# A change to a kernel

A Trainium2 kernel in Tile. Each change is traced through the code before it is run; then its result is given, and at the end why.

## The inputs

From the reference program:

~~~python
D_MODEL = 1024
BATCH = 1
SEQ = 512
DEPTH = 2
HEAD_DIM = 64
MIX_WIDTH = D_MODEL
ATT_Q_HEADS = (MIX_WIDTH // 2) // HEAD_DIM
ATT_KV_HEADS = 2
ATT_GROUP = ATT_Q_HEADS // ATT_KV_HEADS
ATT_WIDTH = ATT_Q_HEADS * HEAD_DIM
ATT_KV_WIDTH = ATT_KV_HEADS * HEAD_DIM
WINDOW = 128
BLOCK = 128
RWKV_HEADS = (MIX_WIDTH // 4) // HEAD_DIM
RWKV_WIDTH = RWKV_HEADS * HEAD_DIM
DECAY_LORA = 64
ICLR_LORA = 64
GATE_LORA = 128
RWKV_GN_EPS = 64e-5
CONV_WIDTH = MIX_WIDTH - ATT_WIDTH - RWKV_WIDTH
CONV_K = 3
ATT_PROJ_WIDTH = ATT_WIDTH + 2 * ATT_KV_WIDTH
RWKV_SIZES = (RWKV_WIDTH, RWKV_WIDTH, RWKV_WIDTH, DECAY_LORA, ICLR_LORA, GATE_LORA)
RWKV_PROJ_WIDTH = 3 * RWKV_WIDTH + DECAY_LORA + ICLR_LORA + GATE_LORA
CONV_PROJ_WIDTH = 3 * CONV_WIDTH
PROJ_WIDTH = ATT_PROJ_WIDTH + RWKV_PROJ_WIDTH + CONV_PROJ_WIDTH
D_FF = 2816
N_MOD = 9
EPS = 1e-6
GRID_W = 64
CTX_LEN = 256
D_MIX = D_MODEL
MLSTM_HEADS = 4
MLSTM_WIDTH = D_MIX // 2
MLSTM_HD = MLSTM_WIDTH // MLSTM_HEADS
def setup_inputs(seed=0):
    out = dict(first_inputs(seed))
    for name, value in second_inputs(seed + 1).items():
        if name != "x":
            out[name + "_2"] = value
    return out
def setup_inputs(seed=0):
    import zlib
    import numpy as np
    out = dict(_drawn_inputs(seed))
    spreads = {}
    factors = {'att_q_gain': 5.88,
     'att_k_gain': 6.168,
     'att_sinks': 10.823,
     'rwkv_w_w2': 8.0,
     'rwkv_a0': 2.925,
     'rwkv_a_w2': 3.176,
     'rwkv_gn_w': 2.806,
     'rwkv_gn_b': 8.0,
     'g_mlstm_norm_2': 12.375,
     'b_dw_2': 8.0,
     'g_conv_ln_2': 12.567,
     'b_conv_ln_2': 33.431,
     'g_post_mix_2': 2.802,
     'g_pre_mlp_2': 2.76,
     'g_post_mlp_2': 2.88}
    for name, (base, spread) in spreads.items():
        noise = np.random.default_rng([zlib.crc32(name.encode()), seed]).standard_normal(out[name].shape)
        drawn = base * np.exp(spread * noise) if base else spread * noise
        out[name] = __import__('jax').numpy.asarray(drawn.astype(out[name].dtype))
    for name, factor in factors.items():
        out[name] = (out[name] * factor).astype(out[name].dtype)
    return out
~~~

## The kernel

This version passes the check below. Parts that the changes do not touch are left out, as marked.

~~~python
import math
from contextlib import ExitStack
import numpy as np
import concourse.bass as bass
import concourse.tile as tile
from concourse import mybir
F32 = mybir.dt.float32
F32R = mybir.dt.float32r
BF16 = mybir.dt.bfloat16
I32 = mybir.dt.int32
AF = mybir.ActivationFunctionType
ALU = mybir.AluOpType
AX = mybir.AxisListType
PSUM = bass.MemoryType.PSUM
D = 1024
T = 512
# ... lines 17 to 19 left out
NH = DFF // 128
# ... lines 21 to 52 left out
def _pack(i):
# ... lines 54 to 60 left out
    for l in range(DEPTH):
# ... lines 62 to 76 left out
        bg = np.zeros((128, 1), f)
        for q in range(4):
            bg[32 * q:32 * q + 4, 0] = i["b_gate_2"][l][q]
        put(f"bg{l}", bg)
# ... lines 81 to 91 left out
    a["ada"] = np.ascontiguousarray(i["w_ada"].transpose(0, 2, 1)).reshape(DEPTH, 72, 128, D)
    a["ada2"] = np.ascontiguousarray(i["w_ada_2"].transpose(0, 2, 1)).reshape(DEPTH, 48, 128, D)
# ... lines 94 to 106 left out
    gates = np.zeros((DEPTH, D, 128), f)
# ... lines 108 to 118 left out
def _consts():
# ... lines 120 to 140 left out
    ang = 2 * np.pi * ((p[:, None] % 64) * (p[None] % 64) % 64) / 64
# ... lines 142 to 144 left out
    def dft(n):
        j = np.arange(n)
        an = 2 * np.pi * (j[:, None] * j[None] % n) / n
        half = np.concatenate([np.cos(an[:, :n // 2 + 2]), -np.sin(an[:, :n // 2])], axis=1) / math.sqrt(n)
        return np.ascontiguousarray(half.reshape(n // 128, 128, n + 2).astype(f))
    quarter = D // 4
    freq = np.exp((-math.log(10000.0) * np.arange(quarter, dtype=f) / quarter).astype(f)).astype(f)
    g = np.zeros((128, 4 * 8 + 4 * 64), f)
    for half, n, off in ((0, 8, 0), (1, 64, 32)):
        an = (freq[:, None] * np.arange(n, dtype=f)[None]).astype(f).astype(np.float64)
        tab = np.concatenate([np.sin(an), np.cos(an)], axis=0)
        g[:, off:off + 4 * n] = tab.reshape(4, 128, n).transpose(1, 0, 2).reshape(128, 4 * n)
    return {"ident": np.eye(128, dtype=f), "c1": c1, "c2": c2, "dft": dft(T), "dftc": dft(TC), "grid": g}
HA, HB = slice(0, 256), slice(256, 512)
PAD_HID = 224
PAD_HID2 = 64
PAD_C = 128
PAD_EP = 64
WPAD = 64
SHIFT = 16
# ... lines 165 to 170 stand in the diff
DEEP = 2
DMORE = 3
PAIR = 4
OFIRST = 3
YORD = (6, 7, 0, 1, 2, 3, 4, 5)
ATT_EVERY = 0.65
DENSE_EVERY = 2
CONV = 1.5
FOUR = 3.6
class MeanSq:
    def __init__(self, k, n=None):
        self.k, self.parts, self.old, self.cnt = k, {}, None, 0
        self.sum = k.one.tile([128, n], F32, name="acc", tag=f"acc{n}") if n else None
    def add(self, src, sl):
        k, nc = self.k, self.k.nc
        n = sl.stop - sl.start
        if self.sum is not None:
            done = all(c in self.parts for c in range(sl.start, sl.stop, 256))
            self.parts.update({c: None for c in range(sl.start, sl.stop, 256)})
            if not done:
                nc.scalar.activation(self.sum[:, sl], src, AF.Square)
                return
        t = k.temp(n, "sqt")
        nc.scalar.activation(t, src, AF.Square)
        if self.sum is not None:
            nc.vector.tensor_add(self.sum[:, sl], self.sum[:, sl], t)
            return
        if self.old is not None:
# ... lines 199 to 201 left out
        if self.old is not None:
            return
        for c in range(0, n, 128):
            part, j = divmod(sl.start + c, 256)
            if part not in self.parts:
                ps = k.pmx.tile([128, 512], F32, name="msq", tag="mx")[:, :4].rearrange("p (j w) -> p j w", w=2)
                nc.tensor.matmul(ps, k.onesP[0:1, 0:128], k.zeros[0:1, :], start=True, stop=False)
                self.parts[part] = [ps, 0]
            p = self.parts[part]
            p[1] += 1
            nc.tensor.matmul(p[0][:, j // 128, :], t[:, c:c + 128], k.meanc, start=False, stop=p[1] == 16 // PAIR)
    def stat(self, sl):
        if self.sum is not None:
            return self.k.stat([self.sum[:, sl]], self.k.meanc, sl.stop - sl.start, (self.k.pmx, "mx"))
        return self.parts.pop(sl.start // 256)[0]
class Norm:
    def __init__(self, k, pool, tag, hs, n, gkey, sh, sc):
# ... lines 219 to 221 left out
        self.X = None
    def __call__(self, acc, sl):
        k, nc = self.k, self.k.nc
        if self.X is None:
            new = lambda: self.pool.tile([128, self.n], F32R, name="xn", tag=self.tag)
            self.X = [(new(), new()) for _ in range(8)]
        n = sl.stop - sl.start
        rs = k.rms_scale(acc, sl)
        for j in range(8):
            t = k.temp(n, "nt")
            g, b = self.gs[:, j:j + 1], self.sh[:, j:j + 1]
            nc.vector.scalar_tensor_tensor(t, self.hs[j][:, sl], g, rs, ALU.mult, ALU.mult)
            hi, lo = self.X[j]
            nc.scalar.activation(hi[:, sl], t, AF.Identity, bias=b)
            nc.vector.scalar_tensor_tensor(lo[:, sl], t, b, hi[:, sl].bitcast(F32), ALU.add, ALU.subtract)
class Kernel:
    def __init__(self, ctx, tc, a):
        self.ctx, self.tc, self.nc, self.a = ctx, tc, tc.nc, a
        nc = self.nc
        pool = lambda name, bufs, **k: ctx.enter_context(tc.tile_pool(name=name, bufs=bufs, **k))
# ... lines 242 to 244 left out
        self.bg = []
        self.one = pool("one", 1)
        self.wraw = pool("wraw", 2)
        self.whp = pool("whp", 4)
        self.wlp = pool("wlp", 4)
        self.modp = pool("modp", 2)
        self.small = pool("small", 4)
        self.tmp = pool("tmp", 3)
        self.xp = pool("xp", 16)
        o = self.one
# ... lines 255 to 260 left out
        nc.vector.memset(self.meanc, 1.0 / D)
# ... lines 262 to 264 left out
    def line_up(self, st, name, n):
        if n:
            st.enter_context(self.tc.tile_pool(name=name, bufs=1)).tile([128, n // 4], F32, name=name, tag=name)
# ... lines 268 to 270 left out
    def temp(self, n, name):
        if n > 256:
            return self.tmp.tile([128, T], F32, name=name, tag="nt")[:, :n]
        if self.more is not None and name != "nt":
            return self.more[0].tile([128, 256], F32, name=name, tag=name, bufs=self.more[1])[:, :n]
        return self.tmp.tile([128, 256], F32, name=name, tag="n2", bufs=3)[:, :n]
    def cond_rows(self, pool, i, after=None):
        nc = self.nc
        out = pool.tile([128, D], F32, name=f"cb{i}", tag=f"cb{i // 2}", bufs=1)
        nc.sync.dma_start(out, self.a["cvec"][i:i + 1, :].to_broadcast([128, D]))
        zero = 0.0
        if after is not None:
            zero = self.small.tile([128, 1], F32, name="zero", tag="zero")
            nc.vector.tensor_scalar(zero.bitcast(I32), after[:, 0:1].bitcast(I32), 0, None, ALU.bitwise_and)
        nc.scalar.activation(out, out, AF.Silu, bias=zero)
        return out
    def ada_piece(self, pool, src, b0, key, j0, cbs, names):
        nc = self.nc
        outs = [self.modp.tile([128, 8], F32, name=n, tag=n) for n in names]
        def step(j):
            raw = pool.tile([128, D], F32, name="adar", tag="adar", bufs=self.adab)
            nc.sync.dma_start(raw, src[b0 + j])
            for cb, ot in zip(cbs, outs):
                junk = pool.tile([128, D], BF16, name="adaj", tag="adaj", bufs=1)
                nc.vector.tensor_tensor_reduce(junk, raw, cb, 1.0, 0.0, ALU.mult, ALU.add, ot[:, j:j + 1])
# ... lines 296 to 298 left out
        self.bg += [lambda j=j: step(j) for j in range(8)]
        return outs
    def spare(self, n=None):
        for _ in range(len(self.bg) if n is None else min(n, len(self.bg))):
            if self.mark is None:
                self.bg.pop(0)()
            else:
                with self.tc.issue_after(self.mark):
                    self.bg.pop(0)()
    def ada1(self, pool, todo, after=None):
        cb = self.cond_rows(pool, 0, after)
        for l, i in todo:
            self.mods[l, i] = self.ada_piece(pool, self.a["ada"][l], 8 * i, f"b_ada{l}", 8 * i, [cb], [f"mod{i}"])[0]
    def ada2(self, pool, l, after=None):
        cbs = [self.cond_rows(pool, 1, after), self.cond_rows(pool, 2, after)]
        for i in (1, 0, 2, 3, 4, 5):
            k = 2 if l == 0 or i < 2 else 1
            self.mods2[l, i] = self.ada_piece(pool, self.a["ada2"][l], 8 * i, f"b_ada2{l}", 8 * i, cbs[:k],
                                              [f"mod{i}", f"modc{i}"][:k])
    def loadw(self, src, pool=None, seg=False):
        nc = self.nc
        srcs = src if isinstance(src, list) else [src]
        raw = self.wraw.tile([128, 1024], F32, name="raw", tag="raw")
        n = 0
        for x in srcs:
            w = x.shape[1]
            nc.sync.dma_start(raw[:, n:n + w], x)
            n += w
        o = SHIFT if seg else 0
        wh = (pool or self.whp).tile([128, 1024 + WPAD], F32R, name="wh", tag="wh")[:, o:o + 1024]
        wl = (pool or self.wlp).tile([128, 1024 + WPAD], F32R, name="wl", tag="wl")[:, o:o + 1024]
        nc.scalar.copy(wh[:, :n], raw[:, :n])
        nc.vector.tensor_sub(wl[:, :n], raw[:, :n], wh[:, :n].bitcast(F32))
        return wh, wl
# ... lines 333 to 348 stand in the diff
            if parts and parts[-1][0] == g[0] and parts[-1][2].stop == g[2].start:
                parts[-1] = (g[0], g[1], slice(parts[-1][2].start, g[2].stop))
            else:
                parts.append(g)
        np_ = len(panels)
        w = panels[0].shape[1]
        two = w <= 512 and np_ % 2 == 0
        if two:
            tail *= 2
        tail = min(tail, np_ - head)
        groups = [(list(range(head)), segs)] if head else []
        groups += [([p, p + 1] if two else [p], parts) for p in range(head, np_ - tail, 1 + two)]
        if tail:
            groups.append((list(range(np_ - tail, np_)), segs))
        for gi, (ps_, sg) in enumerate(groups):
            seg = all(q[2].stop - q[2].start == 256 for q in sg)
            if two:
                W = [x for p in ps_[::2] for t in [self.loadw([panels[p], panels[p + 1]], seg=seg)] for x in ((t, 0), (t, w))]
            else:
                W = [(self.loadw(panels[p], extra if i >= 4 else None, seg), 0) for i, p in enumerate(ps_)]
            side = self.side if head and gi == 0 else 1
            for key, X, sl in sg:
                for c in range(0, len(ps_), side):
                    todo = []
                    for i, (p, (wt, off)) in enumerate(list(zip(ps_, W))[c:c + side]):
                        use = side > 1 or self.ring and gi == len(groups) - 1
                        pool, tag = self.alt if use and self.turn % 4 >= 2 else (self.pmm, "mm") if key == "x" else (self.pmc, "mc")
                        self.turn += 1
                        ps = pool.tile([128, 512], F32, name=tag, tag=tag)[:, :sl.stop - sl.start]
                        todo.append((p, ps, self.mm3_steps(ps, wt, X, sl, off)))
                    for _ in X:
                        for _, _, g in todo:
                            next(g)
                    for p, ps, g in todo:
                        next(g, None)
                        consume(p, key, sl, ps)
                if done and tail and gi == len(groups) - 1:
                    done(key, sl)
            self.spare(1)
    def split(self, hi, lo, src):
        self.nc.scalar.copy(hi, src)
        self.mark = self.nc.vector.tensor_sub(lo, src, hi.bitcast(F32)).ins
    def split_new(self, pool, src, tag, n=T, **k):
        hi = pool.tile([128, n], F32R, name=tag + "h", tag=tag, **k)
        lo = pool.tile([128, n], F32R, name=tag + "l", tag=tag, **k)
        self.split(hi, lo, src)
        return hi, lo
    def scratch(self, name):
        if self.own is None:
# ... lines 398 to 413 left out
    def stat(self, srcs, sel, n, pp):
        nc = self.nc
        nt = n // 128
        w = sel.shape[-1]
        pool, tag = pp
        ps = pool.tile([128, 512], F32, name="stat", tag=tag)[:, :nt * w].rearrange("p (j w) -> p j w", w=w)
        for j in range(nt):
            for k, s in enumerate(srcs):
                nc.tensor.matmul(ps[:, j, :], s[:, j * 128:(j + 1) * 128], sel, start=k == 0, stop=k == len(srcs) - 1)
        return ps
    def spread(self, rs, n, w, pp, wp=None, wb=2):
        nc = self.nc
        pool, tag = pp
        ps = pool.tile([128, 512], F32, name="spr", tag=tag)[:, :n]
        for j in range(n // 128):
            if w == 1:
                lhs = rs[:, j:j + 1].to_broadcast([128, 128])
            else:
                lhs = wp.tile([128, 128], F32, name="wide", tag="wide", bufs=wb)
                nc.vector.tensor_copy(lhs.rearrange("p (w e) -> p w e", w=w),
                                      rs[:, j * w:(j + 1) * w].unsqueeze(2).to_broadcast([128, w, 128 // w]))
            nc.tensor.matmul(ps[:, j * 128:(j + 1) * 128], lhs, self.ident, start=True, stop=True)
        return ps
    def rms_scale(self, acc, sl):
        nc = self.nc
        n = sl.stop - sl.start
        st = acc.stat(sl)
        v = self.scratch("rsv")[:, :n // 128]
        nc.vector.tensor_scalar(v, st[:, :, 0], EPS, None, ALU.add)
        return self.spread(self.rsqrt(v), n, 1, (self.pmx, "mx"))
    def group_rsqrt(self, sq, n, pp, mul, eps):
        st = self.stat([sq], self.c1[:, CI_HS:CI_HS + 2], n, pp)
        v = self.scratch("rsv")[:, :n // 64]
        st = st.rearrange("p j w -> p (j w)")
        if eps is None:
            self.nc.vector.tensor_scalar(v, st, mul, None, ALU.max)
        else:
            self.nc.vector.tensor_scalar(v, st, mul, eps, ALU.mult, ALU.add)
        return self.rsqrt(v)
    def sigmoid(self, dst, src, bias=0.0):
        nc = self.nc
        nc.scalar.activation(dst, src, AF.Tanh, bias=bias, scale=0.5)
        nc.vector.tensor_scalar(dst, dst, 0.5, 0.5, ALU.mult, ALU.add)
    def ffn(self, l, which, norm, gt, nxt, ada=()):
        nc, tc, a = self.nc, self.tc, self.a
# ... lines 459 to 479 stand in the diff
                        sg = sgs.pop((j, sl.start))
                        nc.vector.tensor_mul(sg, sg, ps)
                        self.split(hid[j][0][:, sl], hid[j][1][:, sl], sg)
                panels = [q for j in range(k0, k0 + kc) for q in (wi[j], wi[NH + j])]
                skip = 0
                if pi == 0:
# ... lines 486 to 495 stand in the diff
                def down(m, key, sl, ps):
                    nc.vector.scalar_tensor_tensor(self.h[m][:, sl], ps, hg[:, m:m + 1], self.h[m][:, sl], ALU.mult, ALU.add)
                    if last:
                        acc.add(self.h[m][:, sl], sl)
                if last:
                    ep = st.enter_context(tc.tile_pool(name="ep1", bufs=max(1, FTAIL - 4)))
                    self.more = (st.enter_context(tc.tile_pool(name="more1", bufs=1)), 4)
                self.sweep([wo[m][:, k0 * 128:(k0 + kc) * 128] for m in range(8)],
                           [("x", hid, HA), ("x", hid, HB)], down, tail=FTAIL if last else 0,
                           done=(lambda key, sl: follow(acc, sl)) if last else None, extra=ep if last else None)
                self.more = None
                k0 += kc
        return follow
    def opening(self, hp, adap, panels, up):
        nc, tc, a = self.nc, self.tc, self.a
        M = self.mods
# ... lines 512 to 518 stand in the diff
            nc.sync.dma_start(self.cols[:, :first], a["cols"][:, :first])
            cb = adap.tile([128, D], F32, name="cb0", tag="cb0")
            for j in range(2):
                t = slice(512 * j, 512 * j + 512)
                ps = self.pmy.tile([128, 512], F32, name="cbp", tag="my")
                nc.tensor.matmul(ps, self.onesP[0:1, 0:128], row[:, t], start=True, stop=True)
                nc.scalar.activation(cb[:, t], ps, AF.Silu)
            ms = MeanSq(self, T)
# ... lines 527 to 533 stand in the diff
            acc = [p.tile([128, 512], F32, name="op", tag=t) for p, t in pools]
            nc.scalar.copy(rs, self.rms_scale(ms, slice(0, T)))
            def product(k, p):
                s = slice(k * 128, (k + 1) * 128)
                (wh, wl), (xh, xl) = W[p], X[k]
                nc.tensor.matmul(acc[p], wl[:, s], xh, start=k == 0, stop=False)
                nc.tensor.matmul(acc[p], wh[:, s], xl, start=False, stop=False)
                nc.tensor.matmul(acc[p], wh[:, s], xh, start=False, stop=k == 7)
# ... lines 542 to 550 stand in the diff
            def block(j):
                jj = slice(j, j + 1)
                t = self.temp(T, "nt")
                nc.vector.scalar_tensor_tensor(t, self.h[j], gs[:, jj], rs, ALU.mult, ALU.mult)
                hi, lo = (self.xp.tile([128, T], F32R, name="xn", tag="x") for _ in range(2))
                nc.scalar.activation(hi, t, AF.Identity, bias=sh[:, jj])
                nc.vector.scalar_tensor_tensor(lo, t, sh[:, jj], hi.bitcast(F32), ALU.add, ALU.subtract)
                X.append((hi, lo))
                for p in range(min(j, n6)):
                    product(j, p)
                if j < n6:
                    for k in range(j + 1):
                        product(k, j)
            mod(0)
            for j in range(8):
                if j < n6:
                    W.append(self.loadw(panels[j], wp if j >= 4 else None))
# ... lines 568 to 571 left out
            for p in range(n6):
                up(p, "x", slice(0, T), acc[p])
            nc.sync.dma_start(self.c1, a["c1"])
            M[0, 2] = self.ada_piece(adap, a["ada"][0], 16, "b_ada0", 16, [cb], ["mod2"])[0]
        return X
    def attention(self, l, ap, qkv, Z):
        nc = self.nc
        pp = (self.pmy, "my")
        kn, v = qkv[4], qkv[5]
        hr = [slice(0, 64), slice(64, 128)]
        def scales(z):
            sq = self.tmp.tile([128, T], F32, name="asq", tag="nt")
# ... lines 584 to 595 left out
        pv = self.pmy.tile([128, 512], F32, name="pvt", tag="my")
# ... lines 597 to 599 left out
        nc.scalar.copy(vt.rearrange("p j e -> p (j e)"), pv)
# ... lines 601 to 605 left out
        def scores(q, qs, j, tp):
            ps = [self.pmy.tile([128, 2, 256], F32, name="sc", tag="my") for _ in hr]
            s = ap.tile([128, 2, 2, 256], F32, name="s", tag="s", bufs=2)
            mx = ap.tile([128, 2, 2], F32, name="amx", tag="amx", bufs=3)
            for i in range(2):
                qt = 2 * tp + i
                k0 = max(qt - 1, 0) * 128
                for g, rows in enumerate(hr):
                    nc.tensor.matmul(ps[g][:, i, (0 if qt else 128):], q[rows, qt * 128:(qt + 1) * 128],
                                     kn[rows, k0:(qt + 1) * 128], start=True, stop=True)
            if tp == 0:
                nc.vector.memset(s[:, 0, :, 0:128], -BIG)
            for g in range(2):
                if tp == 0:
# ... lines 620 to 623 left out
            nc.vector.tensor_reduce(mx, s, AX.X, ALU.max)
            sc = qs[:, 2 * tp:2 * tp + 2, :]
            ns = nsink[:, j].unsqueeze(1).to_broadcast([128, 2, 2])
            nm = ap.tile([128, 2, 2], F32, name="anm", tag="anm", bufs=3)
            nc.vector.tensor_mul(nm, mx, sc)
            nc.vector.scalar_tensor_tensor(nm, nm, -1.0, ns, ALU.mult, ALU.min)
            sm = ap.tile([128, 2, 2, 2], F32, name="asm", tag="asm", bufs=3)
            for i in range(2):
                for g in range(2):
                    nc.scalar.activation(s[:, i, g], s[:, i, g], AF.Exp, bias=nm[:, i, g:g + 1],
                                         scale=sc[:, i, g:g + 1], accum_out=sm[:, 0, i, g:g + 1])
            nc.vector.tensor_sub(sm[:, 1], nm, ns)
# ... lines 636 to 642 left out
        def turned(s, tp):
            out = []
            lo = 0 if tp else 128
            for g in range(2):
                pt = self.pmy.tile([128, 2, 2, 128], F32, name="pt", tag="my")
                for i in range(2):
                    for b in range(2):
                        if 2 * tp + i or b:
                            nc.tensor.transpose(pt[:, i, b, :], s[:, i, g, b * 128:(b + 1) * 128], self.ident)
                ptt = ap.tile([128, 2, 2, 128], F32, name="ptt", tag="ptt", bufs=3)
                nc.scalar.copy(flat(ptt)[:, lo:], flat(pt)[:, lo:])
                out.append(ptt)
            return out
        def values(ptt, po, tp):
            for i in range(2):
                qt = 2 * tp + i
                bs = [1] if qt == 0 else [0, 1]
                for n_, b in enumerate(bs):
                    for g, rows in enumerate(hr):
                        nc.tensor.matmul(po[rows, qt * 128:(qt + 1) * 128], vt[:, qt - 1 + b, rows],
# ... lines 663 to 665 left out
        for j in range(4):
            while qkv[j] is None:
# ... lines 668 to 690 left out
    def rwkv_lora(self, l, rp):
# ... lines 692 to 694 left out
        self.half = rp.tile([128, 4], F32, name="half", tag="half")
# ... lines 696 to 717 left out
    def rwkv_group(self, l, rp, P, p, hf):
        nc = self.nc
        N = 256
        lora, half = self.lora, self.half
# ... lines 722 to 726 left out
        ps = lambda nm: self.pmx.tile([128, 512], F32, name=nm, tag="mx")[:, :N]
        pc = slice(p * 128, (p + 1) * 128)
# ... lines 729 to 746 left out
        pa = ps("pa")
        nc.tensor.matmul(pa, lora[64:128, pc], wa[64:128, :], start=True, stop=True)
        al = tl("al")
        self.sigmoid(al, pa, bias=half[:, 2 + p:3 + p])
# ... lines 751 to 771 left out
        pb = ps("pb")
        nc.tensor.matmul(pb, bd, al, start=True, stop=True)
# ... lines 774 to 795 left out
    def rwkv_chunks(self, rp, p, RAV, BKB, ep, yp):
# ... lines 797 to 810 left out
        for hd in range(2):
            pb = self.pmx.tile([128, 4, 128], F32, name="pbk", tag="mx")
# ... lines 813 to 873 left out
        for i, c in enumerate(cs):
            for hd in range(2):
                nc.tensor.matmul(pS[hr[hd], i, :], GT[:, hd, i, 2, :], GT[:, hd, i, 3, :], start=i == 0, stop=False,
                                 skip_group_check=True)
        for i, c in enumerate(cs):
            for hd in range(2):
                if prev[c] is not None:
                    nc.tensor.matmul(pS[hr[hd], i, :], Gm[hr[hd], i, :], prev[c][hr[hd], :], start=False, stop=i == 3,
                                     skip_group_check=True)
            nc.scalar.mul(SS[:, c, :], pS[:, i, :], ep[:, c, 64:65])
            yield
        py = self.pmx.tile([128, 4, 64], F32, name="py", tag="mx")
        new = [True, True]
        for i, c in enumerate(cs):
            for hd in range(2):
                if prev[c] is not None:
                    nc.tensor.matmul(py[hr[hd], i, :], prev[c][hr[hd], :], Rp[hr[hd], i, :], start=new[hd], stop=False,
                                     skip_group_check=True)
                    new[hd] = False
        for i, c in enumerate(cs):
            for hd in range(2):
                nc.tensor.matmul(py[hr[hd], i, :], GT[:, hd, i, 3, :], GT[:, hd, i, 0, :], start=False, stop=i == 3,
                                 skip_group_check=True)
        nc.scalar.copy(yp.rearrange("p (c t) -> p c t", t=64), py)
    @staticmethod
    def mesh(parts):
        parts = [[g, n, 0.0] for g, n in parts]
        while parts:
            for p in list(parts):
                p[2] += p[1]
                while p[2] >= 1:
# ... lines 905 to 911 left out
    def weave(self, parts):
        for _ in self.mesh(parts):
            pass
    def mix1(self, l, norm, gt, nxt):
# ... lines 916 to 920 left out
        X = norm.X
        segs = [("x", X, HA), ("x", X, HB)]
        with ExitStack() as st:
            rp = st.enter_context(tc.tile_pool(name="rp", bufs=1))
            ap = st.enter_context(tc.tile_pool(name="ap", bufs=1))
            self.side, self.ring = 2, False
            self.rwkv_lora(l, rp)
            P = [rp.tile([128, T], F32, name=f"rin{j}", tag=f"rin{j}") for j in range(8)]
            last = rp.tile([128, 8], F32, name="last", tag="last")
            def take(order):
                def f(p, key, sl, ps):
                    j = order[p]
                    self.shift(l, P[j], ps, j, sl, last[:, j:j + 1])
                return f
            order = [6, 7, 2, 0, 4, 3, 1, 5]
            self.sweep([wi[6 + j] for j in order], segs, take(order), head=GRP)
            Zr, qkv, Z = {}, [None] * 6, [None] * 4
            us, cv = {}, {}
            def conv(b, k, ps):
                if k == 0:
                    u = us[b] = self.tmp.tile([128, T], F32, name="cu", tag="nt")
                    nc.scalar.copy(u, ps)
# ... lines 943 to 952 left out
            def att(j, ps):
# ... lines 954 to 959 left out
                nc.scalar.copy(t, ps)
                qkv[j] = t
            def dense():
                todo = [(j, lambda ps, j=j: att(j, ps)) for j in (4, 5, 0, 1, 2, 3)]
                todo += [(14 + 2 * (1, 2, 0)[k] + b, lambda ps, b=b, k=k: conv(b, k, ps)) for b in range(2) for k in range(3)]
                for j, use in todo:
                    W = self.loadw(wi[j])
                    ps = self.pmm.tile([128, 512], F32, name="mm", tag="mm")
                    yield from self.mm3_steps(ps, W, X, slice(0, T))
                    use(ps)
            def heads(p):
                for hf in range(2):
                    Zr[hf, p] = yield from self.rwkv_group(l, rp, P, p, hf)
                    yield
            def attend():
                while qkv[0] is None:
# ... lines 976 to 979 left out
            def product(W, Zs, m, sl, use):
                ps = self.pmm.tile([128, 512], F32, name="mm", tag="mm")[:, :sl.stop - sl.start]
                yield from self.mm3_steps(ps, W[m // 2], Zs, sl, (m % 2) * 512)
                use(m, "x", sl, ps)
            def rest():
                yield from dense()
                cs = [self.split_new(self.xp, cv[b], "x") for b in range(2)]
                W = [self.loadw(wo[1, z], seg=True) for z in range(4)]
                rs = [tuple(self.xp.tile([128, T], F32R, name="xr", tag="x") for _ in range(2)) for _ in range(2)]
                for hf, sl in enumerate((HA, HB)):
                    for p in range(2):
                        while (hf, p) not in Zr:
                            yield
                        self.split(rs[p][0][:, sl], rs[p][1][:, sl], Zr[hf, p])
                    for m in range(8):
                        yield from product(W, rs + cs, m, sl, out)
            self.weave([(heads(0), 1), (heads(1), 1), (attend(), ATT_EVERY), (rest(), DENSE_EVERY)])
            follow = nxt()
            W = [self.loadw(wo[0, z], seg=True) for z in range(4)]
            for sl in (HA, HB):
                for m in range(8):
                    for _ in product(W, Z, m, sl, out):
                        pass
                    acc.add(self.h[m][:, sl], sl)
                follow(acc, sl)
        return follow
    def block1(self):
        nc, a = self.nc, self.a
        with ExitStack() as st:
            self.psum(st, pmm=2, pmx=3, pmy=3)
# ... lines 1010 to 1016 stand in the diff
            for l in range(DEPTH):
                more = [lambda *z, l=l: self.ada1(z[0], [(l, i) for i in (4, 3, 5, 7, 6, 8)], z[1])]
                n = self.ffn(l, 1, follow, lambda: M[l, 2], mk("g_mix", l, 3), ada=more)
                n = self.mix1(l, n, M[l, 5], mk("g_ffn2", l, 6))
                if l + 1 < DEPTH:
                    more = [lambda *z, l=l: self.ada1(z[0], [(l + 1, i) for i in (1, 0, 2)], z[1])]
                    nx = mk("g_ffn1", l + 1, 0)
                else:
                    more = [lambda *z: self.ada2(z[0], 0, z[1])]
                    nx = self.enter2
                follow = self.ffn(l, 2, n, lambda: M[l, 8], nx, ada=more)
        return follow
    def psum(self, st, **bufs):
        for k, n in bufs.items():
            setattr(self, k, st.enter_context(self.tc.tile_pool(name=k, bufs=n, space=PSUM)))
    def gates(self, mp, ps, bias, n, m0, gM):
        nc = self.nc
        nt = n // 128
        tl = lambda nm, tag: mp.tile([128, T], F32, name=nm, tag=tag, bufs=2)[:, :n]
        G, A, F = tl("gG", "q512"), tl("gA", "k512"), tl("gF", "V512")
        RT = mp.tile([128, T], F32, name="gR", tag="qE", bufs=2)[:, :n]
        nc.scalar.activation(G, ps, AF.Identity, bias=bias)
        nc.scalar.activation(A, G, AF.Abs)
        nc.scalar.activation(A, A, AF.Exp, scale=-1.0)
        nc.scalar.activation(A, A, AF.Ln, bias=1.0)
        nc.vector.scalar_tensor_tensor(A, G, 0.0, A, ALU.min, ALU.subtract)
        nc.gpsimd.memset(RT, 0.0)
        M = gM[:, :n]
        for r, step in ((0, 1), (64, -1)):
            a, b = slice(r, r + 4), slice(r + 32, r + 36)
            nc.vector.tensor_tensor_scan(F[a, ::step], self.onesP[b, 0:1].to_broadcast([4, n]), A[b, ::step],
                                         0.0, ALU.mult, ALU.add)
            nc.vector.tensor_sub(RT[a], G[a], F[a])
            nc.vector.tensor_tensor_scan(M[a, ::step], RT[a, ::step], RT[a, ::step],
                                         0.0 if m0 is None else m0[a, :], ALU.max, ALU.max)
            nc.vector.scalar_tensor_tensor(RT[b], F[a], -1.0, M[a], ALU.mult, ALU.subtract)
        yield
        pt = self.pmx.tile([128, 512], F32, name="gT", tag="mx")[:, :n].rearrange("p (j e) -> p j e", e=128)
# ... lines 1055 to 1057 left out
        gc = mp.tile([128, nt, 4, 4], F32, name=tag, tag=tag)
        for j in range(nt):
            nc.vector.tensor_copy(gc[:, j], pt[:, j, :].rearrange("p (q e) -> p q e", e=32)[:, :, 0:4])
        em = mp.tile([128, nt, 2, 4], F32, name="em", tag=f"em{nt}")
# ... lines 1062 to 1064 left out
    def rows_spread(self, mp, src, name):
        nc = self.nc
        out = mp.tile([128, 2, 4], F32, name=name, tag=name)
        dg = mp.tile([128, 4], F32, name="dg", tag="dg", bufs=2)
        for d, r in enumerate((0, 64)):
            nc.vector.tensor_scalar(dg[r:r + 4, :], self.ident[r:r + 4, r:r + 4], src[r:r + 4, :], None, ALU.mult)
            ps = self.pmx.tile([128, 512], F32, name="rsp", tag="mx")[:, 0:4]
# ... lines 1072 to 1076 left out
        nc.scalar.activation(dst, ps, AF.Copy, scale=w[1])
        nc.vector.scalar_tensor_tensor(dst[:, 1:n], ps[:, 0:n - 1], w[0], dst[:, 1:n], ALU.mult, ALU.add)
        nc.vector.scalar_tensor_tensor(dst[:, 0:n - 1], ps[:, 1:n], w[2], dst[:, 0:n - 1], ALU.mult, ALU.add)
    def state(self, mp, k, V1, ws, hd, n):
        nc = self.nc
        nt = n // 128
        pt = self.pmx.tile([128, 512], F32, name="kT", tag="mx")[:, :n].rearrange("p (j e) -> p j e", e=128)
        for j in range(nt):
            nc.tensor.transpose(pt[:, j, :], k[:, j * 128:(j + 1) * 128], self.ident)
        kw = mp.tile([128, 2, nt, 128], F32, name="kw", tag="kw")
        for d in range(2):
            for j in range(nt):
                nc.vector.tensor_scalar(kw[:, d, j, :], pt[:, j, :], ws[:, j, d, hd:hd + 1], None, ALU.mult)
        ps = self.pmx.tile([128, 512], F32, name="psC", tag="mx")[:, 0:260].rearrange("p (d e) -> p d e", d=2)
        for d in range(2):
            for j in range(nt):
                nc.tensor.matmul(ps[:, d, :], kw[:, d, j, :], V1[:, j, :], start=j == 0, stop=j == nt - 1)
        CT = mp.tile([128, 2, 130], F32, name="CT", tag="CT")
        nc.vector.tensor_copy(CT, ps)
        return CT
    def mlstm_head(self, mp, hd, q, k, V1, M, gt, state, sig, gcol, n):
        nc = self.nc
        nt = n // 128
        _, _, gc, em = gt
        Es, qE = [], []
        for d, r in enumerate((0, 64) if n == T else (32, 96)):
            mb = self.pmx.tile([128, 512], F32, name="mb", tag="mx")[:, :n]
# ... lines 1104 to 1106 left out
            dm = self.tmp.tile([128, T], F32, name="dm", tag="nt")[:, :n].rearrange("p (j e) -> p j e", e=128)
            nc.vector.tensor_add(dm, mb.rearrange("p (j e) -> p j e", e=128), tri.unsqueeze(1).to_broadcast([128, nt, 128]))
            E = mp.tile([128, 1280], F32, name="E", tag="big", bufs=4)
            spans, off = [], 0
            for j in range(nt):
                bias = gc[:, j, 2 * d, hd:hd + 1]
                w = (nt - j if d == 0 else j + 1) * 128
                e = E[:, off:off + w]
                off += w
                spans.append(e)
# ... lines 1117 to 1121 left out
            Es.append(spans)
            if state is not None:
                CT, m0b = state
                x = mp.tile([128, T], F32, name="qE", tag="qE", bufs=2)[:, :n]
                nc.scalar.activation(x, mb, AF.Exp, bias=m0b[:, d, hd:hd + 1], scale=-1.0)
                nc.vector.tensor_mul(x, x, q)
                qE.append(x)
            yield
        for j in range(nt):
            ps = self.pmx.tile([128, 512], F32, name="pS", tag="mx")[:, :n]
# ... lines 1132 to 1160 left out
        rs = self.rsqrt(v)
# ... lines 1162 to 1183 left out
        st = self.stat(sq, self.onesP[:, 0:2], n, (self.pmx, "mx"))
# ... lines 1185 to 1193 left out
    def fourier(self, mp, zs, tab, n, both):
        nc = self.nc
        nt = n // 128
        cs = self.c2[:, CJ_DF:CJ_DF + 256]
        for z in zs:
            big = lambda nm: mp.tile([128, 1280], F32R, name=nm, tag="big", bufs=4)[:, 0:1024].rearrange("p (j e) -> p j e", j=4)
            hi, lo = big("GHh"), big("GHl")
# ... lines 1201 to 1221 left out
    def mix2(self, l, NX, NC, gx, gc, nxt):
# ... lines 1223 to 1229 left out
        SZ = {"x": T, "c": TC}
        keys = ["c", "x"] if need else ["x"]
        with ExitStack() as st:
            mst = st.enter_context(ExitStack())
            up = mst.enter_context(tc.tile_pool(name="up", bufs=1))
            mp = mst.enter_context(tc.tile_pool(name="mp", bufs=1))
            self.side, self.ring = 1, False
            Y = {k: [self.yp.tile([128, SZ[k]], F32, name=f"y{k}{j}", tag=f"y{k}{j}") for j in range(8)] for k in keys}
            U = {k: [up.tile([128, SZ[k] + 30], F32, name=f"cu{k}{b}", tag=f"cu{k}{b}") for b in range(2)] for k in keys}
# ... lines 1239 to 1257 left out
            bg = self.col(f"bg{l}")
# ... lines 1259 to 1273 left out
            ws = mp.tile([128, 2, 2, 4], F32, name="ws", tag="ws")
# ... lines 1275 to 1280 left out
            G = {"c": gC, "x": between(self.gates(mp, pg["x"], bg, T, m0[:, 0:1], gM), 1)}
# ... lines 1282 to 1284 left out
            hi = mp.tile([128, 1280], F32R, name="gMh", tag="big", bufs=4)[:, :T]
# ... lines 1286 to 1288 left out
            kc = self.small.tile([128, 12], F32, name="kc", tag="kc", bufs=2)
            nc.vector.tensor_scalar(kc, self.col(f"qkc{l}", 12, 12), 128 ** -0.5, None, ALU.mult)
            def project(hd):
                K, V, Q = {}, {}, {}
# ... lines 1293 to 1314 left out
                CT = self.state(mp, K["c"], V["c"], ws, hd, TC)
# ... lines 1316 to 1321 left out
            def head(hd, K, V, Q, CT):
# ... lines 1323 to 1326 left out
            def steps(panel, consume):
                W = self.loadw(panel)
# ... lines 1329 to 1362 left out
            ep = st.enter_context(tc.tile_pool(name="ep", bufs=max(1, MTAIL - 4)))
# ... lines 1364 to 1367 left out
    def post(self, l, what, O, po, gx, gc, follow):
        nc = self.nc
        G, acc = {}, {}
        for key, gate in (("x", gx), ("c", gc)):
            if gate is not None:
                G[key] = self.small.tile([128, 8], F32, name="gg", tag="gg")
                nc.vector.tensor_mul(G[key], gate, self.col(f"g_post_{what}{l}", 0, 8))
                acc[key] = MeanSq(self)
        def f(key, sl):
            hs = self.h if key == "x" else self.cx
            n = sl.stop - sl.start
            rs = self.rms_scale(po[key], sl)
# ... lines 1380 to 1390 left out
    def mlp2(self, l, NX, NC, gx, gc, nxt, ada=()):
        nc, tc, a = self.nc, self.tc, self.a
        w1, w2 = a["m1"][l], a["m2"][l]
        with ExitStack() as st:
            need = gc is not None
            SZ = {"x": T, "c": TC} if need else {"x": T}
            pieces = (4,) * 8 if need else (8, 8, 8, 8)
            self.line_up(st, "hpad3", PAD_HID2)
            hp = st.enter_context(tc.tile_pool(name="hp3", bufs=2 * pieces[0]))
            sst = st.enter_context(ExitStack())
            adap = sst.enter_context(tc.tile_pool(name="adap2", bufs=1)) if ada else None
            eh = None if need else st.enter_context(tc.tile_pool(name="ep3", bufs=max(1, HLAST - 4)))
            self.side, self.ring = 1, False
            segs = [("x", NX.X, HA), ("x", NX.X, HB)] + ([("c", NC.X, HA)] if need else [])
            O = {k: [self.yp.tile([128, n], F32, name=f"o{k}{m}", tag=f"y{k}{m}") for m in range(8)] for k, n in SZ.items()}
            po = {k: MeanSq(self, SZ[k]) for k in SZ}
            k0 = 0
            for pi, kc in enumerate(pieces):
                last = pi == len(pieces) - 1
                o = {"x": 0, "c": 3 * SHIFT}
                hid = {k: [tuple(hp.tile([128, n + (64 if o[k] else 0)], F32R, name="hid", tag=f"hid{k}")[:, o[k]:o[k] + n]
                                 for _ in range(2)) for _ in range(kc)] for k, n in SZ.items()}
                def up(p, key, sl, ps):
                    t = self.tmp.tile([128, T], F32, name="hr", tag="nt")[:, :sl.stop - sl.start]
                    nc.scalar.activation(t, ps, AF.Relu)
                    nc.scalar.activation(t, t, AF.Square)
                    hi, lo = hid[key][p]
                    self.split(hi[:, sl], lo[:, sl], t)
# ... lines 1419 to 1434 left out
                if deep:
                    sst.close()
                    ep = st.enter_context(tc.tile_pool(name="ep2", bufs=deep))
                    self.more = (st.enter_context(tc.tile_pool(name="more2", bufs=1)), DMORE)
                    n0 = kc - deep
                    W = [(self.loadw(w1[k0 + n0 + i], ep, True), 0) for i in range(deep)]
# ... lines 1441 to 1470 left out
    def block2(self, NX):
        nc, a, m = self.nc, self.a, self.mods2
        with ExitStack() as st:
# ... lines 1474 to 1478 left out
            self.yp = st.enter_context(self.tc.tile_pool(name="yp2", bufs=1))
# ... lines 1480 to 1490 left out
            NC = nc_("g_pre_mix", 0, 0)
# ... lines 1492 to 1517 left out
~~~

## The check

Each version is built for the chip and then run in the instruction-level simulator with its race detector on. The run must end, and the outputs must be finite and agree with the reference within bounds. A version can fail by a data race, a semaphore race, a deadlock, NaN or inf, wrong values, a read of memory that it has not written, or a refusal by the build. The simulator fills memory that was never written with NaN and refuses most reads of bytes that still belong to an earlier tile. Tile gives a tile its slot at its first write; tiles of one tag take their slots in the order in which the code first writes them, while other ready work may be reordered; a deadlock over slots is found when the kernel is built.

## Change 1, to the kernel above

~~~diff
--- before.py
+++ after.py
@@ -165,6 +165,11 @@
 OPEN = 5
 GRP = 4
 HLAST = 6
+PIECES = "NNNSS", "SNSSN", "SNSSN", "SNSSNSS"
+SGB = 4
+PAD_Z = 64
+PAD_T = 192
+ZB = 8
 FTAIL = 7
 MTAIL = 8
 MORE = 3
@@ -333,16 +338,85 @@
     def mm3(self, *a, **k):
         for _ in self.mm3_steps(*a, **k):
             pass
-    def mm3_steps(self, ps, W, X, sl, off=0):
+    def mm3_steps(self, ps, W, X, sl, off=0, start=True, **kw):
         nc = self.nc
         wh, wl = W
         n = len(X)
         for k, (xh, xl) in enumerate(X):
             s = slice(off + k * 128, off + (k + 1) * 128)
-            nc.tensor.matmul(ps, wl[:, s], xh[:, sl], start=k == 0, stop=False)
-            nc.tensor.matmul(ps, wh[:, s], xl[:, sl], start=False, stop=False)
-            nc.tensor.matmul(ps, wh[:, s], xh[:, sl], start=False, stop=k == n - 1)
+            nc.tensor.matmul(ps, wl[:, s], xh[:, sl], start=start and k == 0, stop=False, **kw)
+            nc.tensor.matmul(ps, wh[:, s], xl[:, sl], start=False, stop=False, **kw)
+            nc.tensor.matmul(ps, wh[:, s], xh[:, sl], start=False, stop=k == n - 1, **kw)
             yield
+    def seven_sums(self, pool, X):
+        nc = self.nc
+        out = []
+        for j in range(4):
+            q = [self.tmp.tile([128, T], F32, name="qt", tag="nt") for _ in range(2)]
+            for z, (hi, lo) in zip(q, (X[j], X[j + 4])):
+                nc.vector.tensor_add(z, hi.bitcast(F32), lo.bitcast(F32))
+            t = self.wraw.tile([128, 1024], F32, name="raw", tag="raw")
+            t1, t2, t3, t4 = (t[:, 256 * i:256 * i + 256] for i in range(4))
+            nc.vector.tensor_sub(t1, q[0][:, HB], q[0][:, HA])
+            nc.vector.tensor_sub(t2, q[1][:, HB], t1)
+            nc.vector.tensor_sub(t3, q[1][:, HB], q[0][:, HB])
+            nc.vector.tensor_sub(t4, q[1][:, HA], t2)
+            out.append(self.split_new(pool, t, "tz", 1024, bufs=8))
+        return out
+    def seven(self, zp, up_, gsrc, usrc, X, TX, sg, uu, use):
+        nc = self.nc
+        H1, H2 = slice(0, 512), slice(512, 1024)
+        g = self.wraw.tile([128, 1024], F32, name="raw", tag="raw")
+        nc.sync.dma_start(g, gsrc)
+        u = up_.tile([128, 1024], F32, name="ru", tag="ru", bufs=1)
+        nc.sync.dma_start(u, usrc)
+        o = slice(SHIFT, SHIFT + 1024)
+        G, S = ([p.tile([128, 1024 + WPAD], F32R, name=n, tag=n)[:, o] for p, n in ((self.whp, "wh"), (self.wlp, "wl"))]
+                for _ in range(2))
+        half = lambda: self.tmp.tile([128, T], F32, name="ws", tag="nt")
+        def zsplit(src):
+            hi, lo = (zp.tile([128, 512], F32R, name="wz", tag="wz", bufs=ZB) for _ in range(2))
+            nc.scalar.copy(hi, src)
+            nc.vector.tensor_sub(lo, src, hi.bitcast(F32))
+            return hi, lo
+        nc.scalar.copy(G[0], g)
+        nc.vector.tensor_sub(G[1], g, G[0].bitcast(F32))
+        s1, s2 = half(), half()
+        nc.vector.tensor_add(s1, u[:, H1], u[:, H2])
+        nc.vector.tensor_sub(s2, s1, g[:, H1])
+        for z, h in ((s2, H2), (s1, H1)):
+            nc.scalar.copy(S[0][:, h], z)
+            nc.vector.tensor_sub(S[1][:, h], z, S[0][:, h].bitcast(F32))
+        s3 = half()
+        nc.vector.tensor_sub(s3, g[:, H1], u[:, H1])
+        S3 = zsplit(s3)
+        A22 = zsplit(u[:, H2])
+        s4 = half()
+        nc.vector.tensor_sub(s4, g[:, H2], s2)
+        S4 = zsplit(s4)
+        bank = lambda pool, tag: pool.tile([128, 512], F32, name=tag, tag=tag)[:, :256]
+        pa, pb = bank(self.pmm, "mm"), bank(self.pmx, "mx")
+        part = lambda i: slice(256 * i, 256 * i + 256)
+        prod = lambda ps, W, Y, sl, off=0, start=True: self.mm3(ps, W, Y, sl, off, start, skip_group_check=True)
+        U = self.tmp.tile([128, 256], F32, name="U", tag="n2", bufs=3)
+        prod(pa, G, X[:4], HA)
+        nc.scalar.copy(U, pa)
+        prod(pb, S, TX, part(1), 512)
+        nc.vector.tensor_add(U, U, pb)
+        pc = bank(self.pmy, "my")
+        prod(pc, S3, TX, part(2))
+        nc.vector.tensor_add(uu[:, HB], U, pc)
+        pd = bank(self.pmy, "my")
+        prod(pd, S, TX, part(0))
+        nc.vector.tensor_add(uu[:, HB], uu[:, HB], pd)
+        prod(pa, G, X[4:], HA, 512, False)
+        nc.scalar.activation(sg[:, HA], pa, AF.Silu)
+        prod(pc, A22, TX, part(3), 0, False)
+        nc.vector.tensor_add(uu[:, HA], U, pc)
+        prod(pd, S4, X[4:], HB, 0, False)
+        nc.vector.tensor_add(sg[:, HB], U, pd)
+        nc.scalar.activation(sg[:, HB], sg[:, HB], AF.Silu)
+        use()
     def sweep(self, panels, segs, consume, head=0, tail=0, done=None, extra=None):
         parts = []
         for g in segs:
@@ -459,21 +533,22 @@
         wi, wo = a[f"f{which}i"][l], a[f"f{which}o"][l]
         with ExitStack() as st:
             self.line_up(st, "hpad", PAD_HID)
-            hp = st.enter_context(tc.tile_pool(name="hp", bufs=16))
+            hp = st.enter_context(tc.tile_pool(name="hp", bufs=2 * max(map(len, PIECES))))
             adap = st.enter_context(tc.tile_pool(name="adap", bufs=1))
             self.side, self.ring = 2, True
             hg = self.small.tile([128, 8], F32, name="hg", tag="hg")
             acc = MeanSq(self, T)
-            k0 = 0
-            pieces = (8, 7, 7)
-            for pi, kc in enumerate(pieces):
-                last = pi == len(pieces) - 1
+            k0, TX = 0, None
+            sst = st.enter_context(ExitStack())
+            for pi, kinds in enumerate(PIECES):
+                kc = len(kinds)
+                last = pi == len(PIECES) - 1
                 hid = [tuple(hp.tile([128, T], F32R, name="hid", tag="hid") for _ in range(2)) for _ in range(kc)]
                 sgs = {}
                 def up(p, key, sl, ps):
                     j, n = p // 2, sl.stop - sl.start
                     if p % 2 == 0:
-                        sg = hp.tile([128, T], F32, name="sg", tag="sg", bufs=3)[:, :n]
+                        sg = hp.tile([128, T], F32, name="sg", tag="sg", bufs=SGB)[:, :n]
                         nc.scalar.activation(sg, ps, AF.Silu)
                         sgs[j, sl.start] = sg
                     else:
@@ -486,10 +561,32 @@
                     X = norm.X if norm else self.opening(hp, adap, panels, up)
                     skip = 0 if norm else OPEN
                     self.bg.append(lambda: [f(adap, hid[1][0][:, HB]) for f in ada])
-                self.sweep(panels[skip:], [("x", X, HA), ("x", X, HB)], lambda p, *z: up(p + skip, *z),
-                           head=0 if pi or skip else GRP)
+                segs = [("x", X, HA), ("x", X, HB)]
+                j = 0
+                while j < kc:
+                    if kinds[j] == "S":
+                        sg, uu = (hp.tile([128, T], F32, name="sg", tag="sg", bufs=SGB) for _ in range(2))
+                        def use():
+                            nc.vector.tensor_mul(sg, sg, uu)
+                            self.split(*hid[j], sg)
+                        self.seven(zp, rp, panels[2 * j], panels[2 * j + 1], X, TX, sg, uu, use)
+                        self.spare(j % 2)
+                        j += 1
+                        continue
+                    e = min([z for z in range(j, kc) if kinds[z] == "S"] or [kc])
+                    p0 = max(2 * j, skip)
+                    self.sweep(panels[p0:2 * e], segs, lambda p, *z: up(p + p0, *z), head=0 if p0 or pi else GRP)
+                    j = e
+                    if pi == 0 and TX is None:
+                        self.line_up(sst, "zpad", PAD_Z)
+                        zp = sst.enter_context(tc.tile_pool(name="zp", bufs=1))
+                        self.line_up(sst, "tpad", PAD_T)
+                        tp = sst.enter_context(tc.tile_pool(name="tp", bufs=1))
+                        rp = sst.enter_context(tc.tile_pool(name="rup", bufs=1))
+                        TX = self.seven_sums(tp, X)
                 if last:
                     self.spare()
+                    sst.close()
                     follow = nxt()
                 if pi == 0:
                     nc.vector.tensor_scalar(hg, gt(), 1.0, 0.5, ALU.add, ALU.mult)
@@ -512,7 +609,8 @@
         n6 = OPEN
         with ExitStack() as st:
             wp = st.enter_context(tc.tile_pool(name="w6", bufs=n6 - 4))
-            one = lambda nm: adap.tile([128, 8], F32, name=nm, tag=nm)
+            mp = st.enter_context(tc.tile_pool(name="mod0", bufs=1))
+            one = lambda nm: mp.tile([128, 8], F32, name=nm, tag=nm)
             first = _OFF["b_ada0"][0] + 72
             row = adap.tile([1, D], F32, name="crow", tag="crow")
             nc.sync.dma_start(row, a["cvec"][0:1, :])
@@ -527,7 +625,7 @@
             for j in range(8):
                 nc.sync.dma_start(self.h[j], a["x"][j])
                 ms.add(self.h[j], slice(0, T))
-            rs = hp.tile([128, T], F32, name="rs0", tag="sg", bufs=3)
+            rs = hp.tile([128, T], F32, name="rs0", tag="sg", bufs=SGB)
             sc, sh, gs = one("sc0"), one("sh0"), one("gs0")
             X, W = [], []
             pools = [(self.pmm, "mm")] * 2 + [(self.pmy, "my")] * 3
@@ -542,9 +640,9 @@
             def mod(j):
                 jj = slice(j, j + 1)
                 for o, i in ((sc, 1), (sh, 0)):
-                    raw = adap.tile([128, D], F32, name="adar", tag="adar", bufs=self.adab)
+                    raw = mp.tile([128, D], F32, name="adar", tag="adar", bufs=4)
                     nc.sync.dma_start(raw, a["ada"][0][8 * i + j])
-                    junk = adap.tile([128, D], BF16, name="adaj", tag="adaj", bufs=1)
+                    junk = mp.tile([128, D], BF16, name="adaj", tag="adaj", bufs=1)
                     nc.vector.tensor_tensor_reduce(junk, raw, cb, 1.0, 0.0, ALU.mult, ALU.add, o[:, jj])
                     nc.vector.tensor_scalar(o[:, jj], o[:, jj], self.col("b_ada0", 8 * i + j), float(i), ALU.add, ALU.add)
                 nc.vector.tensor_mul(gs[:, jj], sc[:, jj], self.col("g_ffn10", j))
@@ -1010,7 +1108,7 @@
             self.alt = self.pmy, "my"
             one1 = st.enter_context(self.tc.tile_pool(name="one1", bufs=1))
             self.c1 = one1.tile([128, CI_END], F32, name="c1", tag="c1")
-            self.mods, self.mods2, self.adab = {}, {}, 4
+            self.mods, self.mods2, self.adab = {}, {}, 2
             M = self.mods
             follow = None
             mk = lambda g, l, i: lambda: Norm(self, self.xp, "x", self.h, T, f"{g}{l}", M[l, i], M[l, i + 1])
~~~

### Trace

1. The hunks in order.
 - Constants: `PIECES`, `SGB = 4`, pads, `ZB = 8`.
 - `mm3_steps` gains `start` and `**kw`. New `seven_sums` uses tags `nt`, `raw`, `tz`. New `seven` uses `raw`, `ru`, `wh`, `wl`, `nt`, `wz`, `n2` and banks `mm`, `mx`, `my`, `my`.
 - `ffn`: `hp` has 14 slots instead of 16, there are four pieces, and an inner stack `sst` appears.
 - `ffn`: the one sweep becomes a loop over "N" and "S" columns, with `self.spare(j % 2)` after each "S".
 - `opening`: the modulation tiles move to pool `mod0`; `rs0` takes `bufs=SGB`.
 - `block1`: `adab` goes from 4 to 2.

2. Do the pieces cover the width? The lengths are 5, 5, 5, 7, which sum to 22 = 2816/128 = `NH`. The longest is 7, so `hid` has 14 slots. Piece 0 takes 10, and piece 1 writes its tiles after piece 0's down sweep in code order, so slots come back. Covered.

3. Is the seven-product scheme right? Let A11, A12 be the halves of `g`, A21, A22 those of `u`, and B11, B12, B21, B22 the quarters of X.
 - `s1` = A21+A22, `s2` = s1-A11, `s3` = A11-A21, `s4` = A12-s2.
 - `t1` = B12-B11, `t2` = B22-t1, `t3` = B22-B12, `t4` = B21-t2.
 - `S` holds s1 in columns 0..511 and s2 in 512..1023. `prod(pb, S, TX, part(1), 512)` is s2·t2, so U = A11·B11 + s2·t2.
 - `uu[:, HB]` = U + s3·t3 + s1·t1, the up half for B. `pa` then adds A12·B21, the gate half for A.
 - `pc` adds A22·t4, and t4 carries the minus sign, so `uu[:, HA]` = U + s3·t3 - A22(t2-B21). `pd` adds s4·B22, so `sg[:, HB]` = U + s1·t1 + s4·B22.
 All four quarters agree with Winograd's form.

4. Does accumulation survive the read between two chains? The second `prod(pa, ..., 512, False)` has no `start`, so the written bits of `pa` must still be set. `pa` is a live tile with its own bank, and no other `start=True` lands there. The Trainium skill's PSUM page says a matmul without `first_mm` adds where the bit is set and that engine reads do not touch the bits. The same holds for `pc` and `pd`. The ACT read of `pa` against PE's later write is ordered by Tile's tracking. Each operand is SBUF or one PSUM input on VectorE, which is legal.

5. Can slots deadlock in `seven`? `nt` has 3 slots: s1, s2, s3, then s4 waits for s1, whose last read is the copy and subtract into `S`, already in front. `wz` takes 6 of 8. `my` takes 2 of 3. `raw` takes one of 2, and `wh`, `wl` two of 4 each. `sg` and `uu` take two of 4 `sg` slots. No cycle appears.

6. Is `sgs` keyed consistently after the opening? There `up` runs for p = 0..4 with slice 0:512, leaving `sgs[2, 0]`. The remaining sweep has `p0 = max(0, 5) = 5`, `e = 3`, `head=0`, so it takes the one panel 5 with merged parts 0:512 and pops `(2, 0)`. With `norm`, `head=4` and panels 0..3 run in halves on keys 0 and 256, while 4 and 5 run merged. The keys match.

7. The sweep that shrank also drained background work. Who writes `M[0, 2]` before its reader? In the opening,
 `M[0, 2] = self.ada_piece(adap, a["ada"][0], 16, "b_ada0", 16, [cb], ["mod2"])[0]`
 does not compute anything: `self.bg += [lambda j=j: step(j) for j in range(8)]` queues eight steps. Step j fills column j through `ot[:, j:j + 1]`. Then `self.bg.append(...)` puts the next modulation behind them as a ninth item.

8. Count the steps popped before the read in layer 0, first ffn, piece 0 = "NNNSS".
 - j = 0: the sweep over `panels[5:6]` has one group, ending in `self.spare(1)`: step 0 issues.
 - `seven_sums` calls no `spare`.
 - j = 3, "S": `self.spare(3 % 2)` = `spare(1)`: step 1 issues.
 - j = 4, "S": `self.spare(4 % 2)` = `spare(0)`; `min(0, ...)` pops nothing.
 - `if last:` is false at pi = 0, so the full `self.spare()` is not run.
 Two of eight steps have issued. Before the change the sweep over 16 - 5 = 11 panels gave 11 groups and 11 pops, enough for all eight steps and the ninth item.

9. The next line is `nc.vector.tensor_scalar(hg, gt(), 1.0, 0.5, ALU.add, ALU.mult)` under `if pi == 0:`, with `gt` = `lambda: M[l, 2]`. It reads the whole [128, 8] tile. Columns 2..7 have no writer traced yet; their steps pop only in the down sweep that follows, one per group. Tile orders accesses in traced order, so those later writes wait for the read and cannot feed it. Could left-out lines help? Lines 296 to 298 sit inside `step`, and lines 568 to 571 precede the `ada_piece` call, so neither can pop these items. Tag `mod2` in `modp` has no earlier tile at this point, so the bytes are unwritten.

10. What follows from it? `hg` columns 2..7 carry the simulator's NaN fill, and `down` multiplies `ps` by `hg[:, m:m + 1]` into `self.h[m]` for m = 2..7, so the residual is spoiled as well. In later ffn calls `gt()` names pieces queued and drained earlier, which does not alter the first meeting.

11. Remaining places, briefly. `hid[1]` in the queued lambda is looked up late, but whichever piece is current, columns are written in code order before later pops in the down sweep. `sst.close()` runs before `ep1` is opened, so the stack order holds. The `mod0` tiles are used only inside `opening`. The total of SBUF cannot be formed, since several pools are left out.

12. Forecast: the fault of steps 8 and 9 is fixed by traced order, so it is met on every schedule, early in the first layer. A read of six never-written columns of `mod2` comes first, with NaN as its consequence. A refusal for space stays possible but has no printed support. The version should fail on that read.

Verdict before the run: it reads memory that it has not written, or goes out of bounds (chance of passing: 5 in 100).

### Result

The version read memory that it had not written, or went out of bounds.

~~~text
RuntimeError: Attempt to read data for sbuf tensor mod2_510 (id: 123) accessed memory that's partially uninitialized
~~~

## Trying a fix

Steps 8 and 9 found this: `mod2_510` is the [128, 8] tile behind `M[0, 2]`, and "partially uninitialized" matches columns 2..7, whose six steps are still queued when `gt()` is read. The repair issues those six first, leaving the ninth item queued.

~~~diff
--- before.py
+++ after.py
@@ -590,4 +590,6 @@
                     follow = nxt()
                 if pi == 0:
+                    if not norm:
+                        self.spare(len(self.bg) - 1)
                     nc.vector.tensor_scalar(hg, gt(), 1.0, 0.5, ALU.add, ALU.mult)
                 def down(m, key, sl, ps):
~~~

After two pops the queue holds six steps and the lambda, so `len(self.bg) - 1` is six and every column is written before `hg`. The lambda then pops in the first down group, after the last reader of the old `cb0`, while `hid` is still piece 0's. Later calls find their modulation drained. No tile or pool is added. The remaining risk is a value or race fault in the new code that this read hid. Chance of passing: 80 in 100.

The patched version passed the check.

The run confirms that issuing the six queued steps ahead of the `hg` read clears the refusal, and that no further fault shows in the simulator; the patched version was not run on a chip. The patch cures the fault, since the missing columns are now really written. It gives up only the chance to spread those six steps over the down sweep; the seven-product part stays whole.

## Why change 1 failed

The rule comes from the message: here the read of unwritten bytes is refused. The order comes from the code, since a queued step exists only once it is popped. Before the change, the 11 groups left in the first sweep popped all eight steps and the ninth item ahead of the read.

A chip would likely be harmed: six gate columns would be whatever the bytes held, and the later writes follow the read (not run).

The trace in hindsight. Steps 7 to 9 decided it, and they hold. The recount agrees with the trace: lengths 5 + 5 + 5 + 7 = 22, 14 `hid` slots, 11 pops before, two after, six of 8 `wz` slots.

The result settles the doubt about lines 296 to 298 and 568 to 571: they do not fill the tile in time. Step 10's NaN in `self.h` was not reached, as the simulator stopped at the read. Step 11 covers pops in the down sweep only; with `norm` no `mod2` steps are queued in front, so the appended item is popped after the head group, by when `hid[1]` is written by panels 2 and 3. SBUF space was left unsummed; the patched version changes no pool, tag or tile shape, so its pass indicates that the failing version's pools fit as well.

To carry over. When a change shortens or splits a loop that also drains queued work, recount the pops before the first read of every tile that the queue writes. Do it first where that read is of the whole tile and each queued step fills one column.
